# Group-norm and gating stage of the RWKV branch (finish_rwkv): head pairs handled two per loop trip, with doubled buffers and all eight PSUM banks

A Trainium2 kernel in raw Bass, reviewed for correctness before it was run.

## The reference

~~~python
import jax
import jax.numpy as jnp
from jax import lax
import numpy as np
D_MODEL = 1024
BATCH = 1
SEQ = 1024
DEPTH = 1
HEAD_DIM = 64
N_Q_HEADS = 8
N_KV_HEADS = 2
Q_PER_KV = N_Q_HEADS // N_KV_HEADS
ATTN_WIDTH = N_Q_HEADS * HEAD_DIM
ATTN_KV_WIDTH = N_KV_HEADS * HEAD_DIM
ATTN_COLS = ATTN_WIDTH + 2 * ATTN_KV_WIDTH
WINDOW = 128
ATTN_BLOCK = 128
ROPE_THETA = 10000.0
N_RWKV_HEADS = 8
RWKV_WIDTH = N_RWKV_HEADS * HEAD_DIM
DECAY_RANK = 32
ICLR_RANK = 32
GATE_RANK = 96
RWKV_COLS = 3 * RWKV_WIDTH + 2 * DECAY_RANK + 2 * ICLR_RANK + GATE_RANK
IN_COLS = ATTN_COLS + RWKV_COLS
MIX_WIDTH = ATTN_WIDTH + RWKV_WIDTH
RWKV_GN_EPS = 64e-5
PEER_HEADS = 8
PEER_NKEYS = 128
PEER_EXPERTS = PEER_NKEYS * PEER_NKEYS
PEER_QDIM = 256
PEER_HALF = PEER_QDIM // 2
PEER_TOPK = 16
PEER_CHUNK = 128
LN_EPS = 1e-5
DEEPNORM_ALPHA = (2.0 * DEPTH) ** 0.25
DEEPNORM_BETA = (8.0 * DEPTH) ** -0.25
kernel_name = 'hybrid_attn_rwkv7_peer_encoder_layer'
def layer_norm(x, g, b):
    xf = x.astype(jnp.float32)
    mu = jnp.mean(xf, -1, keepdims=True)
    var = jnp.mean(jnp.square(xf - mu), -1, keepdims=True)
    y = (xf - mu) * lax.rsqrt(var + LN_EPS) * g.astype(jnp.float32) + b.astype(jnp.float32)
    return y.astype(x.dtype)
def rotary(t):
    s = t.shape[1]
    pos = jnp.arange(s, dtype=jnp.float32)
    inv_freq = ROPE_THETA ** (-jnp.arange(0, HEAD_DIM, 2, dtype=jnp.float32) / HEAD_DIM)
    ang = pos[:, None] * inv_freq[None, :]
    ang = jnp.concatenate([ang, ang], -1)[:, None, :]
    tf = t.astype(jnp.float32)
    t1, t2 = jnp.split(tf, 2, -1)
    rot = jnp.concatenate([-t2, t1], -1)
    return (tf * jnp.cos(ang) + rot * jnp.sin(ang)).astype(t.dtype)
def banded_window_attention(q, k, v, sink):
    b, s = q.shape[:2]
    nb = s // ATTN_BLOCK
    qb = q.reshape(b, nb, ATTN_BLOCK, N_KV_HEADS, Q_PER_KV, HEAD_DIM)
    def neighbours(t):
        tp = jnp.pad(t, ((0, 0), (ATTN_BLOCK, ATTN_BLOCK), (0, 0), (0, 0)))
        tb = tp.reshape(b, nb + 2, ATTN_BLOCK, N_KV_HEADS, HEAD_DIM)
        return jnp.concatenate([tb[:, :-2], tb[:, 1:-1], tb[:, 2:]], axis=2)
    kw = neighbours(k)
    vw = neighbours(v)
    logits = jnp.einsum('bnqhgd,bnkhd->bnhgqk', qb, kw).astype(jnp.float32) * (HEAD_DIM ** -0.5)
    qpos = jnp.arange(s).reshape(nb, ATTN_BLOCK)
    kpos = (jnp.arange(nb)[:, None] - 1) * ATTN_BLOCK + jnp.arange(3 * ATTN_BLOCK)[None, :]
    valid = ((jnp.abs(qpos[:, :, None] - kpos[:, None, :]) <= WINDOW)
             & (kpos[:, None, :] >= 0) & (kpos[:, None, :] < s))
    logits = jnp.where(valid[None, :, None, None], logits, -1e30)
    sink_l = sink.astype(jnp.float32).reshape(N_KV_HEADS, Q_PER_KV)[None, None, :, :, None, None]
    m = jnp.maximum(jnp.max(logits, -1, keepdims=True), sink_l)
    e = jnp.exp(logits - m)
    probs = e / (jnp.sum(e, -1, keepdims=True) + jnp.exp(sink_l - m))
    out = jnp.einsum('bnhgqk,bnkhd->bnqhgd', probs.astype(v.dtype), vw)
    return out.reshape(b, s, ATTN_WIDTH)
def centred_token_shift(p, mu_prev, mu_next):
    zero = jnp.zeros_like(p[:, :1])
    p_prev = jnp.concatenate([zero, p[:, :-1]], 1)
    p_next = jnp.concatenate([p[:, 1:], zero], 1)
    return p + mu_prev * (p_prev - p) + mu_next * (p_next - p)
def wkv7_step(state, inp):
    r, w, k, v, kk, a = inp
    sa = jnp.einsum('bhvk,bhk->bhv', state, -kk)
    state = (state * w[:, :, None, :]
             + sa[..., :, None] * (kk * a)[:, :, None, :]
             + v[..., :, None] * k[:, :, None, :])
    y = jnp.einsum('bhvk,bhk->bhv', state, r)
    return state, y
def wkv7_scan(r, w, k, v, kk, a, reverse):
    def tm(t):
        return jnp.moveaxis(t, 1, 0)
    s0 = jnp.zeros((r.shape[0], N_RWKV_HEADS, HEAD_DIM, HEAD_DIM), jnp.float32)
    _, y = lax.scan(wkv7_step, s0, (tm(r), tm(w), tm(k), tm(v), tm(kk), tm(a)), reverse=reverse)
    return jnp.moveaxis(y, 0, 1)
def rwkv7_bidirectional(p, mu_prev, mu_next, w0, w2, a0, a2, g2, k_k, k_a, r_k, lnx_g, lnx_b):
    f32 = jnp.float32
    b, s, _ = p.shape
    p = centred_token_shift(p.astype(f32), mu_prev.astype(f32), mu_next.astype(f32))
    cuts = np.cumsum([RWKV_WIDTH, RWKV_WIDTH, RWKV_WIDTH, 2 * DECAY_RANK, 2 * ICLR_RANK]).tolist()
    r, k, v, wd, ad, gd = jnp.split(p, cuts, -1)
    wd = wd.reshape(b, s, 2, DECAY_RANK)
    ad = ad.reshape(b, s, 2, ICLR_RANK)
    w_log = -jax.nn.softplus(-(w0.astype(f32) + jnp.einsum('bsdr,drc->bsdc', jnp.tanh(wd), w2.astype(f32)))) - 0.5
    decay = jnp.exp(-jnp.exp(w_log))
    a = jax.nn.sigmoid(a0.astype(f32) + jnp.einsum('bsdr,drc->bsdc', ad, a2.astype(f32)))
    g = jax.nn.sigmoid(gd) @ g2.astype(f32)
    def heads(t):
        return t.reshape(t.shape[:-1] + (N_RWKV_HEADS, HEAD_DIM))
    kk = heads(k * k_k.astype(f32))
    kk = kk * lax.rsqrt(jnp.maximum(jnp.sum(jnp.square(kk), -1, keepdims=True), 1e-24))
    k_dir = k[:, :, None, :] * (1.0 + (a - 1.0) * k_a.astype(f32))
    rh = heads(r)
    vh = heads(v)
    y = (wkv7_scan(rh, heads(decay[:, :, 0]), heads(k_dir[:, :, 0]), vh, kk, heads(a[:, :, 0]), False)
         + wkv7_scan(rh, heads(decay[:, :, 1]), heads(k_dir[:, :, 1]), vh, kk, heads(a[:, :, 1]), True))
    mu = jnp.mean(y, -1, keepdims=True)
    var = jnp.mean(jnp.square(y - mu), -1, keepdims=True)
    y = ((y - mu) * lax.rsqrt(var + RWKV_GN_EPS)).reshape(b, s, RWKV_WIDTH)
    y = y * lnx_g.astype(f32) + lnx_b.astype(f32)
    k_mean = heads(0.5 * (k_dir[:, :, 0] + k_dir[:, :, 1]))
    bonus = jnp.sum(rh * k_mean * r_k.astype(f32), -1, keepdims=True) * vh
    return (y + bonus.reshape(b, s, RWKV_WIDTH)) * g
def peer_ffn(h, wq, keys, u, v):
    b, s, d = h.shape
    t = b * s
    ht = h.reshape(t, d)
    q = (ht @ wq).reshape(t, PEER_HEADS, 2, PEER_HALF).astype(jnp.float32)
    sc = jnp.einsum('thpc,hpnc->thpn', q, keys.astype(jnp.float32))
    s1, i1 = lax.top_k(sc[:, :, 0], PEER_TOPK)
    s2, i2 = lax.top_k(sc[:, :, 1], PEER_TOPK)
    cand = (s1[..., :, None] + s2[..., None, :]).reshape(t, PEER_HEADS, PEER_TOPK * PEER_TOPK)
    cs, ci = lax.top_k(cand, PEER_TOPK)
    idx = (jnp.take_along_axis(i1, ci // PEER_TOPK, -1) * PEER_NKEYS
           + jnp.take_along_axis(i2, ci % PEER_TOPK, -1))
    gate = jax.nn.softmax(cs, -1).astype(h.dtype)
    n_chunks = t // PEER_CHUNK
    n_sel = PEER_HEADS * PEER_TOPK
    def chunk(args):
        hc, ic, gc = args
        z = jnp.einsum('cd,ced->ce', hc, u[ic])
        return jnp.einsum('ce,ced->cd', gc * jax.nn.gelu(z, approximate=False), v[ic])
    y = lax.map(chunk, (ht.reshape(n_chunks, PEER_CHUNK, d),
                        idx.reshape(n_chunks, PEER_CHUNK, n_sel),
                        gate.reshape(n_chunks, PEER_CHUNK, n_sel)))
    return y.reshape(b, s, d)
def setup_inputs(seed: int = 0) -> dict:
    key = jax.random.key(seed)
    ks = jax.random.split(key, 26)
    f32 = jnp.float32
    L = DEPTH
    def nrm(k, shape, scale):
        return jax.random.normal(k, shape, f32) * scale
    x = nrm(ks[0], (BATCH, SEQ, D_MODEL), 1.0)
    col_scale = jnp.ones((IN_COLS,), f32)
    col_scale = col_scale.at[ATTN_WIDTH + ATTN_KV_WIDTH:ATTN_COLS].set(DEEPNORM_BETA)
    col_scale = col_scale.at[ATTN_COLS + 2 * RWKV_WIDTH:ATTN_COLS + 3 * RWKV_WIDTH].set(DEEPNORM_BETA)
    w_in = nrm(ks[1], (L, D_MODEL, IN_COLS), D_MODEL ** -0.5) * col_scale
    mu_prev = jax.random.uniform(ks[2], (L, RWKV_COLS), f32, 0.0, 0.4)
    mu_next = jax.random.uniform(ks[3], (L, RWKV_COLS), f32, 0.0, 0.4)
    w0 = jax.random.uniform(ks[4], (L, 2, RWKV_WIDTH), f32, -4.0, 1.0)
    w2 = nrm(ks[5], (L, 2, DECAY_RANK, RWKV_WIDTH), 0.3 * DECAY_RANK ** -0.5)
    a0 = nrm(ks[6], (L, 2, RWKV_WIDTH), 0.5)
    a2 = nrm(ks[7], (L, 2, ICLR_RANK, RWKV_WIDTH), ICLR_RANK ** -0.5)
    g2 = nrm(ks[8], (L, GATE_RANK, RWKV_WIDTH), GATE_RANK ** -0.5)
    k_k = 0.85 + nrm(ks[9], (L, RWKV_WIDTH), 0.05)
    k_a = 1.0 + nrm(ks[10], (L, RWKV_WIDTH), 0.05)
    r_k = nrm(ks[11], (L, N_RWKV_HEADS, HEAD_DIM), 0.1)
    lnx_g = 1.0 + nrm(ks[12], (L, RWKV_WIDTH), 0.05)
    lnx_b = nrm(ks[13], (L, RWKV_WIDTH), 0.02)
    sink = nrm(ks[14], (L, N_Q_HEADS), 0.5)
    w_out = nrm(ks[15], (L, MIX_WIDTH, D_MODEL), DEEPNORM_BETA * MIX_WIDTH ** -0.5)
    ln1_g = 1.0 + nrm(ks[16], (L, D_MODEL), 0.05)
    ln1_b = nrm(ks[17], (L, D_MODEL), 0.02)
    peer_wq = nrm(ks[18], (L, D_MODEL, PEER_HEADS * PEER_QDIM), D_MODEL ** -0.5)
    peer_keys = nrm(ks[19], (L, PEER_HEADS, 2, PEER_NKEYS, PEER_HALF), PEER_HALF ** -0.5)
    peer_u = nrm(ks[20], (L, PEER_EXPERTS, D_MODEL), DEEPNORM_BETA * D_MODEL ** -0.5)
    peer_v = nrm(ks[21], (L, PEER_EXPERTS, D_MODEL), DEEPNORM_BETA)
    ln2_g = 1.0 + nrm(ks[22], (L, D_MODEL), 0.05)
    ln2_b = nrm(ks[23], (L, D_MODEL), 0.02)
    return {'x': x, 'w_in': w_in, 'mu_prev': mu_prev, 'mu_next': mu_next,
            'w0': w0, 'w2': w2, 'a0': a0, 'a2': a2, 'g2': g2,
            'k_k': k_k, 'k_a': k_a, 'r_k': r_k, 'lnx_g': lnx_g, 'lnx_b': lnx_b,
            'sink': sink, 'w_out': w_out, 'ln1_g': ln1_g, 'ln1_b': ln1_b,
            'peer_wq': peer_wq, 'peer_keys': peer_keys, 'peer_u': peer_u, 'peer_v': peer_v,
            'ln2_g': ln2_g, 'ln2_b': ln2_b}
def reference(x, w_in, mu_prev, mu_next, w0, w2, a0, a2, g2, k_k, k_a, r_k, lnx_g, lnx_b,
              sink, w_out, ln1_g, ln1_b, peer_wq, peer_keys, peer_u, peer_v, ln2_g, ln2_b):
    b, s, _ = x.shape
    h = x
    for l in range(DEPTH):
        proj = h @ w_in[l]
        q, k, v, pr = jnp.split(proj, [ATTN_WIDTH, ATTN_WIDTH + ATTN_KV_WIDTH, ATTN_COLS], -1)
        q = rotary(q.reshape(b, s, N_Q_HEADS, HEAD_DIM))
        k = rotary(k.reshape(b, s, N_KV_HEADS, HEAD_DIM))
        v = v.reshape(b, s, N_KV_HEADS, HEAD_DIM)
        y_attn = banded_window_attention(q, k, v, sink[l])
        y_rwkv = rwkv7_bidirectional(pr, mu_prev[l], mu_next[l], w0[l], w2[l], a0[l], a2[l], g2[l],
                                     k_k[l], k_a[l], r_k[l], lnx_g[l], lnx_b[l]).astype(h.dtype)
        mix = jnp.concatenate([y_attn, y_rwkv], -1) @ w_out[l]
        h = layer_norm(DEEPNORM_ALPHA * h + mix, ln1_g[l], ln1_b[l])
        f = peer_ffn(h, peer_wq[l], peer_keys[l], peer_u[l], peer_v[l])
        h = layer_norm(DEEPNORM_ALPHA * h + f, ln2_g[l], ln2_b[l])
    return h
_drawn_inputs = setup_inputs
def setup_inputs(seed=0):
    import zlib
    import numpy as np
    out = dict(_drawn_inputs(seed))
    spreads = {}
    factors = {'w2': 5.252,
     'k_k': 4.673,
     'k_a': 2.955,
     'lnx_g': 3.531,
     'lnx_b': 5.66,
     'sink': 8.0,
     'ln2_b': 2.913}
    for name, (base, spread) in spreads.items():
        noise = np.random.default_rng([zlib.crc32(name.encode()), seed]).standard_normal(out[name].shape)
        drawn = base * np.exp(spread * noise) if base else spread * noise
        out[name] = jnp.asarray(drawn.astype(out[name].dtype))
    for name, factor in factors.items():
        out[name] = (out[name] * factor).astype(out[name].dtype)
    return out
~~~

## The kernel before

This version passed the check below.

Parts that the change does not touch are left out, as marked.

~~~python
from contextlib import ExitStack
import numpy as np
import concourse.bass as bass
from concourse import mybir
F32 = mybir.dt.float32
U32 = mybir.dt.uint32
ALU = mybir.AluOpType
ACT = mybir.ActivationFunctionType
AX = mybir.AxisListType
ds = bass.ds
P = 128
SEQ = 1024
D = 1024
KT = D // P
TT = SEQ // P
HD = 64
NH = 8
HP = NH // 2
CH = 64
NC = SEQ // CH
XS = 5
NFT = 14
NAT = 6
WIN = 3 * P
PADDED = SEQ + 2 * P
ALPHA = 2.0 ** 0.25
DECAY = float(np.exp(-0.5))
GN_EPS = 64e-5
LN_EPS = 1e-5
NEG = -1e30
PH = 8
NK = 128
TOPK = 16
NSEL = PH * TOPK
GRP = 8
NG = NSEL // GRP
WQ_LOADS = 1 + KT // 2
HALF = 512
W0F, W0B, A0F, A0B, KKS, KA, RK, LNG, LNB, KAC = range(10)
NPAR = 9
def allocator(nc, ctx, prefix=""):
    def sb(name, shape, dtype=F32):
        return ctx.enter_context(nc.sbuf_tensor(prefix + name, list(shape), dtype))
    return sb
class Semaphores:
# ... lines 46 to 48 left out
    def __call__(self, name, from_zero=False):
        s = self.ctx.enter_context(self.nc.semaphore(self.prefix + name))
# ... lines 51 to 66 left out
def project(nc, banks, x_t, w_tiles, xT, feat, at, mu):
    total = NFT + NAT
    with ExitStack() as ctx:
# ... lines 70 to 125 left out
        def _(dve):
            dve.wait_ge(mu_in, seen(32))
            dve.tensor_tensor(m0, mp, mn, ALU.add).then_inc(links, 1)
            dve.wait_ge(links, seen(1))
            dve.tensor_scalar(m0, m0, -1.0, 1.0, ALU.mult, ALU.add).then_inc(links, 1)
            dve.wait_ge(links, seen(2))
            def shift(f, j, b):
                def new(a, n):
# ... lines 134 to 136 left out
                for h in range(2):
                    dve.wait_ge(copied[b][h], seen(j + 1))
                dve.tensor_scalar(new(0, SEQ), old(0, SEQ), m0[:, ds(f, 1)], None, ALU.mult).then_inc(links, 1)
                dve.wait_ge(links, seen(2 * f + 3))
                dve.scalar_tensor_tensor(new(1, SEQ - 1), old(0, SEQ - 1), mp[:, ds(f, 1)],
                                         new(1, SEQ - 1), ALU.mult, ALU.add).then_inc(links, 1)
                dve.wait_ge(links, seen(2 * f + 4))
                dve.scalar_tensor_tensor(new(0, SEQ - 1), old(1, SEQ - 1), mn[:, ds(f, 1)],
                                         new(0, SEQ - 1), ALU.mult, ALU.add).then_inc(shifted, 1)
            copies(dve, 1, dve.tensor_copy, shift)
def attend(nc, banks, at, mixT, consts, rope, masks, sink, perm, attended):
    ident = consts["ident"]
    with ExitStack() as ctx:
# ... lines 150 to 221 left out
        with nc.Block() as block:
# ... lines 223 to 244 left out
            def _(pe):
                def block_of(n, qs, ks, vs):
                    pe.wait_ge(staged, seen(3 * n + 3))
                    for p in range(4):
                        for s in range(2):
                            pe.wait_ge(masked, seen(8 * n + 2 * p + s - 3 if p >= 2 else 8 * n))
                            pe.matmul(banks[2 * (p % 2) + s][:, 0:WIN], qs[s * HD:(s + 1) * HD, p, :],
                                      ks[s * HD:(s + 1) * HD, :], start=True, stop=True
                                      ).then_inc(logits, 1)
                    for p in range(4):
# ... lines 255 to 262 left out
                        for s in range(2):
# ... lines 264 to 267 left out
                            for c in range(3):
                                last = pe.matmul(banks[6 + p % 2][s * HD:(s + 1) * HD, 0:P],
                                                 vs[:, c * P + s * HD:c * P + (s + 1) * HD],
                                                 pT[:, s, c * P:(c + 1) * P], start=(c == 0), stop=(c == 2))
                        last.then_inc(out_done, 1)
# ... lines 273 to 276 left out
            def _(dve):
                with dve.Fori(0, TT) as n:
                    for q in range(2):
                        hs = slice(4 * q, 4 * q + 4)
                        base = 21 + 8 * n + 2 * q
                        for i in range(4 * q, 4 * q + 4):
                            dve.wait_ge(logits, seen(8 * n + i + 1))
                            dve.wait_ge(turnd, seen(8 * n))
                            dve.scalar_tensor_tensor(lg[:, i, :], banks[i % 4][:, 0:WIN], HD ** -0.5,
                                                     mask[:, ds(n, 1), :].rearrange("p a k -> p (a k)"),
                                                     ALU.mult, ALU.add).then_inc(masked, 1)
                        dve.wait_ge(masked, seen(8 * n + 4 * q + 4))
                        dve.tensor_reduce(st[:, 0, hs], lg[:, hs], AX.X, ALU.max).then_inc(chain, 1)
# ... lines 290 to 295 left out
                    for q in range(2):
                        hs = slice(4 * q, 4 * q + 4)
                        base = 21 + 8 * n + 4 + 2 * q
                        dve.wait_ge(expd, seen(10 * n + 5 * q + 5))
                        dve.tensor_tensor(st[:, 5, hs], st[:, 5, hs], st[:, 4, hs], ALU.add).then_inc(chain, 1)
                        dve.wait_ge(chain, seen(base + 1))
                        dve.reciprocal(st[:, 0, hs], st[:, 5, hs]).then_inc(chain, 1)
                        dve.wait_ge(chain, seen(base + 2))
                        for i in range(4 * q, 4 * q + 4):
# ... lines 305 to 324 left out
def prepare_chunks(nc, ps, feat, consts, low_rank, params, chunks, gates):
    ones = consts["ones"]
    with ExitStack() as ctx:
        sb, sem = allocator(nc, ctx, "pc_"), Semaphores(nc, ctx, "pc_")
        lr = sb("lr", [P, 5, P])
        par_all = sb("par_all", [P, HP, NPAR])
        par = sb("par", [P, NPAR + 1])
        reset = sb("reset", [P, SEQ])
        sg = [sb(f"sg{d}", [P, SEQ]) for d in range(2)]
# ... lines 334 to 338 left out
        X = sb("X", [P, SEQ])
        Y = sb("Y", [P, SEQ])
        E = sb("E", [P, SEQ])
        half = sb("half", [P, NC])
        nxt = sb("nxt", [P, 2, NC])
        st = [sb(f"st{d}", [P, NC, XS, CH]) for d in range(2)]
        names = ("par_in lr_in scans_ready ranks keyed squared summed rooted links xy exps gate_in "
                 "kd_made gated staged_v written sigs floored bonus_in bonus_sum bonus_out g_prod g_out")
        (par_in, lr_in, scans_ready, ranks, keyed, squared, summed, rooted, links, xy, exps, gate_in,
         kd_made, gated, staged_v, written, sigs, floored, bonus_in, bonus_sum, bonus_out, g_prod,
         g_out) = (sem(n) for n in names.split())
        apart = sem("apart")
# ... lines 351 to 354 left out
        slots = feat[:].rearrange("p (f t) -> p f t", t=SEQ)
        def slot(f, hp):
            return feat[:, ds((f + hp) * SEQ, SEQ)]
        def by_chunk(t):
            return t[:].rearrange("p (c t) -> p c t", t=CH)
        @block.sync
        def _(sp):
            sp.dma_start(par_all[:], params).then_inc(par_in, 16)
            with sp.Fori(0, HP) as hp:
                sp.wait_ge(g_prod, seen(hp))
                sp.sem_inc(apart, 1)
# ... lines 366 to 374 left out
            for d in range(2):
                sp.wait_ge(stored[d], seen(2 * 16 * HP))
        @block.tensor
        def _(pe):
            with pe.Fori(0, HP) as hp:
                pe.wait_ge(lr_in, seen(16 * hp + 16))
                pe.wait_ge(g_out, seen(hp))
                pe.wait_ge(bonus_out, seen(hp))
                pe.wait_ge(floored, seen(hp))
                for x in range(4):
                    for h in range(2):
# ... lines 386 to 388 left out
                    last.then_inc(ranks, 1)
                pe.wait_ge(squared, seen(hp + 1))
                pe.wait_ge(sigs, seen(4 * hp + 4))
                for h in range(2):
# ... lines 393 to 406 left out
        def _(pool):
            pool.memset(reset[:], 1.0).then_inc(scans_ready, 1)
            pool.wait_ge(scans_ready, seen(1))
            pool.memset(by_chunk(reset)[:, :, 0:1], 0.0).then_inc(scans_ready, 1)
            with pool.Fori(0, HP) as hp:
                for d in range(2):
                    pool.wait_ge(stored[d], seen(32 * hp))
                    pool.sem_inc(apart, 1)
                    pool.tensor_copy(st[d][:, :, 4, :],
                                     slot(8, hp).rearrange("p (c t) -> p c t", t=CH)).then_inc(staged_v, 1)
        @block.scalar
        def _(act):
            with act.Fori(0, HP) as hp:
                act.wait_ge(written, seen(hp + 1))
                act.activation(kk[:], slot(4, hp), ACT.Copy, scale=par[:, KKS:KKS + 1]).then_inc(keyed, 1)
                act.wait_ge(keyed, seen(hp + 1))
                act.activation(nrm[:], kk[:], ACT.Square).then_inc(squared, 1)
                for x, (to, col) in enumerate(((sg[0], W0F), (sg[1], W0B), (a[0], A0F), (a[1], A0B))):
                    act.wait_ge(ranks, seen(4 * hp + x + 1))
                    act.activation(to[:], ps[:, 2 * x * HALF:(2 * x + 2) * HALF], ACT.Sigmoid,
                                   bias=par[:, col:col + 1]).then_inc(sigs, 1)
                act.wait_ge(sigs, seen(4 * hp + 4))
                for d in range(2):
                    act.activation(kd[d][:], a[d][:], ACT.Identity, scale=par[:, KA:KA + 1],
                                   bias=par[:, KAC:KAC + 1]).then_inc(kd_made, 1)
                act.wait_ge(floored, seen(hp + 1))
                act.activation(nrm[:], nrm[:], ACT.Sqrt).then_inc(rooted, 1)
                for d in range(2):
                    act.wait_ge(gate_in, seen(2 * hp + d + 1))
# ... lines 436 to 449 left out
                act.wait_ge(bonus_in, seen(hp + 1))
                act.copy(slot(0, hp), ps[:, 4 * HALF:6 * HALF]).then_inc(g_out, 1)
        @block.vector
        def _(dve):
            per_pair = 14
            n = [0]
            dve.wait_ge(par_in, seen(16))
            dve.wait_ge(scans_ready, seen(2))
            with dve.Fori(0, HP) as hp:
                def link(ins):
                    n[0] += 1
                    ins.then_inc(links, 1)
                    dve.wait_ge(links, seen(hp * per_pair + n[0]))
                k, r, v = slot(4, hp), slot(0, hp), slot(8, hp)
                dve.wait_ge(bonus_out, seen(hp))
                link(dve.tensor_copy(par[:, 0:NPAR], par_all[:, ds(hp, 1), :].rearrange("p a c -> p (a c)")))
                dve.tensor_scalar(par[:, KAC:KAC + 1], par[:, KA:KA + 1], -1.0, 1.0, ALU.mult, ALU.add
                                  ).then_inc(written, 1)
                dve.wait_ge(written, seen(hp + 1))
                dve.wait_ge(summed, seen(hp + 1))
                dve.tensor_scalar(nrm[:], ps[:, 0:2 * HALF], 1e-24, None, ALU.max).then_inc(floored, 1)
                dve.wait_ge(rooted, seen(hp + 1))
                link(dve.reciprocal(nrm[:], nrm[:]))
                link(dve.tensor_tensor(kk[:], kk[:], nrm[:], ALU.mult))
                for d in range(2):
                    dve.wait_ge(sigs, seen(4 * hp + 4))
                    link(dve.tensor_tensor_scan(cs[:], reset[:], sg[d][:], 0.0, ALU.mult, ALU.add))
                    link(dve.tensor_scalar(half[:], by_chunk(cs)[:, :, CH - 1], 0.5, None, ALU.mult))
                    dve.wait_ge(gated, seen(2 * hp + d))
                    a0, b0 = (0, 1) if d == 0 else (1, 0)
                    dve.tensor_tensor(nxt[:, d, a0:a0 + NC - 1], half[:, 0:NC - 1], half[:, 1:NC], ALU.add)
                    edge = NC - 1 if d == 0 else 0
                    dve.tensor_copy(nxt[:, d, edge:edge + 1], half[:, edge:edge + 1]).then_inc(gate_in, 1)
                    link(dve.tensor_tensor(by_chunk(X), by_chunk(cs),
                                           half[:].unsqueeze(2).broadcast_to([P, NC, CH]), ALU.subtract))
                    dve.tensor_tensor(Y[:], X[:], sg[d][:], ALU.subtract).then_inc(xy, 1)
                    dve.wait_ge(kd_made, seen(2 * hp + d + 1))
                    link(dve.tensor_tensor(kd[d][:], kd[d][:], k, ALU.mult))
                    link(dve.tensor_tensor(a[d][:], a[d][:], kk[:], ALU.mult))
                    eA, eR = (Y, X) if d == 0 else (X, Y)
                    dve.wait_ge(exps, seen(6 * hp + 3 * d + 3))
# ... lines 491 to 499 left out
                    dve.wait_ge(staged[d], seen(4 * hp + 4))
                link(dve.tensor_tensor(kd[0][:], kd[0][:], kd[1][:], ALU.add))
                dve.scalar_tensor_tensor(X[:], kd[0][:], par[:, RK:RK + 1], r, ALU.mult, ALU.mult
                                         ).then_inc(bonus_in, 1)
                dve.wait_ge(bonus_sum, seen(hp + 1))
                dve.wait_ge(staged_v, seen(2 * hp + 2))
                dve.scalar_tensor_tensor(v, ps[:, 2 * HALF:4 * HALF], 0.5, v, ALU.mult, ALU.mult
                                         ).then_inc(bonus_out, 1)
            assert n[0] == per_pair
def run_chunks(nc, ps, feat, mixT, consts, chunks, gates, tri, tri_l):
    ident = consts["ident"]
    G = 2 * HP
    LEVELS = 5
    with ExitStack() as ctx:
# ... lines 514 to 541 left out
        block = ctx.enter_context(nc.Block())
        loads = 16 * 2 * (1 + 2 * HP)
        def bank(n, k=1):
            return ps[:, n * HALF:(n + k) * HALF]
        def pairs(ap, w=CH):
            return ap.rearrange("p (g c) -> p g c", c=w)
        def blocks(ap, s):
            rows = ap[s * HD:(s + 1) * HD]
            return rows if ap.shape[2] == CH else rows[:, :, s * CH:(s + 1) * CH]
        def atleast(eng, sem, value):
# ... lines 552 to 565 left out
        def _(sp):
# ... lines 567 to 569 left out
            def load(t, back, b):
                for d in range(2):
                    of = chunks[d, ds(back if d else t, 1)].rearrange("o p (h x t) -> p (o h) x t", x=XS, t=CH)
                    sp.dma_start(stk[b][:, d * HP:(d + 1) * HP], of[:, :, 0:3]).then_inc(loaded[b], 16)
                    for s in range(2):
                        for h in range(HP):
                            sp.dma_start(dia[b][s * HD:(s + 1) * HD, d * HP + h, :, s * CH:(s + 1) * CH],
                                         of[s * HD:(s + 1) * HD, h, 1:5]).then_inc(loaded[b], 16)
            for b in range(2):
                load(b, NC - 1 - b, b)
# ... lines 580 to 685 left out
        def _(dve):
            dve.wait_ge(consts_in, seen(48))
            dve.wait_ge(cleared, seen(1))
            def tri_of(rows, x):
                return tri_s[rows, :, x, :].unsqueeze(2).broadcast_to([rows.stop - rows.start, 2, HP, CH])
            def tril_of(rows):
                return tril_s[rows].unsqueeze(2).broadcast_to([rows.stop - rows.start, 2, HP, CH])
            def by_dir(ap):
                return ap.rearrange("p (d h) c -> p d h c", d=2)
            def part(base, x):
                return bank(base, 2).rearrange("p (d h x c) -> p d h x c", d=2, x=2, c=CH)[:, :, :, x, :]
            every = slice(0, P)
            halves = [slice(s * HD, (s + 1) * HD) for s in range(2)]
            def mask_products(t, b):
                dve.wait_ge(made, seen(4 * t + 1))
# ... lines 701 to 709 left out
                last.then_inc(seeded, 1)
                dve.tensor_tensor(x_s[:], nt_s[:], eye[:].unsqueeze(1).broadcast_to([P, G, CH]), ALU.add
                                  ).then_inc(xadded, 1)
                dve.wait_ge(made, seen(4 * t + 3))
# ... lines 714 to 723 left out
            def add_level(t, k):
                dve.wait_ge(xprod, seen(LEVELS * t + k))
                dve.wait_ge(xadded, seen(LEVELS * t + k))
                if k < LEVELS:
                    dve.tensor_tensor(x_s[:], x_s[:], pairs(bank(4)), ALU.add).then_inc(xadded, 1)
                    return
                for s in range(2):
                    last = dve.tensor_tensor(blocks(x_d, s), blocks(x_s, s), pairs(bank(4))[halves[s]], ALU.add)
                last.then_inc(x_ready, 1)
            def step(t, b, prepares, advances):
# ... lines 734 to 747 left out
                if advances:
                    dve.tensor_copy(gs[:, 0:HP].unsqueeze(2), gates[:, 0, :, ds(p, 1)]).then_inc(gs_ready, 1)
                    dve.tensor_copy(gs[:, HP:G].unsqueeze(2), gates[:, 1, :, ds(NC - 1 - p, 1)]
                                    ).then_inc(gs_ready, 1)
                    dve.wait_ge(s_made, seen(p + 1))
# ... lines 753 to 764 left out
        def _(act):
            halves = [slice(s * HD, (s + 1) * HD) for s in range(2)]
            def keep_squares(t, k):
                act.wait_ge(squares, seen(LEVELS * t + k))
                for s in range(2):
                    last = act.copy(blocks(l_d, s), pairs(bank(1))[halves[s]])
                last.then_inc(l_dia, 1)
                if k < LEVELS:
                    act.copy(l_s[:], pairs(bank(1))).then_inc(l_stk, 1)
            def step(t, b, prepares, advances):
                p = t - 1
                if prepares:
                    act.wait_ge(made, seen(4 * t + 4))
                    act.copy(v_d[b], pairs(bank(5, 2), P))
                    for s in range(2):
                        last = act.copy(blocks(v_s[b], s), pairs(bank(5, 2), P)[halves[s], :, s * CH:(s + 1) * CH])
                    last.then_inc(v_ready, 1)
                    act.wait_ge(turned, seen(2 * t + 1))
                    act.copy(b_d[b], pairs(bank(2, 2), P)).then_inc(natural, 1)
                    act.wait_ge(turned, seen(2 * t + 2))
                    act.copy(k_d[b], pairs(bank(5, 2), P)).then_inc(natural, 1)
                    keep_squares(t, 1)
                    keep_squares(t, 2)
                if advances:
                    act.wait_ge(u_made, seen(p + 1))
                    for s in range(2):
                        last = act.copy(blocks(u_d, s), pairs(bank(3))[halves[s]])
                    last.then_inc(u_dia, 1)
                    act.copy(u_s[:], pairs(bank(3))).then_inc(u_copied, 1)
                if prepares:
                    keep_squares(t, 3)
                if advances:
                    act.wait_ge(y_made, seen(p + 1))
                    act.copy(feat[:].rearrange("p (f t) -> p f t", t=SEQ)[:, 4:8, ds(p * CH, CH)],
                             pairs(bank(5))[:, 0:HP])
                    act.copy(mixT[:, 4:8, ds((NC - 1) * CH - p * CH, CH)], pairs(bank(5))[:, HP:G]
                             ).then_inc(y_copied, 1)
                if prepares:
                    keep_squares(t, 4)
                    keep_squares(t, 5)
            steps(act, step)
def finish_rwkv(nc, ps, feat, mixT, consts, params):
    ones = consts["ones"]
    with ExitStack() as ctx:
        sb, sem = allocator(nc, ctx, "fr_"), Semaphores(nc, ctx, "fr_")
        par_all = sb("par_all", [P, HP, NPAR])
        par = sb("par", [P, NPAR])
        y = sb("y", [P, SEQ])
        sq = sb("sq", [P, SEQ])
        names = "par_in links added mean_made centred squared var_made floored rooted"
        (par_in, links, added, mean_made, centred, squared, var_made, floored,
         rooted) = (sem(n) for n in names.split())
        sem.start()
        block = ctx.enter_context(nc.Block())
        def slot(f, hp):
            return feat[:, ds((f + hp) * SEQ, SEQ)]
        def mixed(hp):
            return mixT[:].rearrange("p k t -> p (k t)")[:, ds((4 + hp) * SEQ, SEQ)]
        @block.sync
        def _(sp):
            sp.dma_start(par_all[:], params).then_inc(par_in, 16)
            sp.wait_ge(par_in, seen(16))
        def head_sums(pe, base, of, done):
            for h in range(2):
                last = pe.matmul(ps[:, (base + h) * HALF:(base + h + 1) * HALF], ones[:],
                                 of[:, h * HALF:(h + 1) * HALF], start=True, stop=True)
            last.then_inc(done, 1)
        @block.tensor
        def _(pe):
            with pe.Fori(0, HP) as hp:
                pe.wait_ge(added, seen(hp + 1))
                head_sums(pe, 0, y, mean_made)
                pe.wait_ge(squared, seen(hp + 1))
                head_sums(pe, 2, sq, var_made)
        @block.scalar
        def _(act):
            with act.Fori(0, HP) as hp:
                act.wait_ge(centred, seen(hp + 1))
                act.activation(sq[:], y[:], ACT.Square).then_inc(squared, 1)
                act.wait_ge(floored, seen(hp + 1))
                act.activation(sq[:], sq[:], ACT.Sqrt).then_inc(rooted, 1)
        @block.vector
        def _(dve):
            per_pair = 6
            dve.wait_ge(par_in, seen(16))
            with dve.Fori(0, HP) as hp:
                n = [0]
                def link(ins):
                    n[0] += 1
                    ins.then_inc(links, 1)
                    dve.wait_ge(links, seen(hp * per_pair + n[0]))
                link(dve.tensor_copy(par[:], par_all[:, ds(hp, 1), :].rearrange("p a c -> p (a c)")))
                dve.tensor_tensor(y[:], slot(4, hp), mixed(hp), ALU.add).then_inc(added, 1)
                dve.wait_ge(mean_made, seen(hp + 1))
                dve.wait_ge(added, seen(hp + 1))
                dve.scalar_tensor_tensor(y[:], ps[:, 0:2 * HALF], -1.0 / HD, y[:], ALU.mult, ALU.add
                                         ).then_inc(centred, 1)
                dve.wait_ge(var_made, seen(hp + 1))
                dve.tensor_scalar(sq[:], ps[:, 2 * HALF:4 * HALF], 1.0 / HD, GN_EPS, ALU.mult, ALU.add
                                  ).then_inc(floored, 1)
                dve.wait_ge(rooted, seen(hp + 1))
                link(dve.reciprocal(sq[:], sq[:]))
                link(dve.tensor_tensor(y[:], y[:], sq[:], ALU.mult))
                link(dve.tensor_scalar(y[:], y[:], par[:, LNG:LNG + 1], par[:, LNB:LNB + 1], ALU.mult, ALU.add))
                link(dve.tensor_tensor(y[:], y[:], slot(8, hp), ALU.add))
                link(dve.tensor_tensor(mixed(hp), y[:], slot(0, hp), ALU.mult))
                assert n[0] == per_pair
class Norm:
    def __init__(self, sb, sem, name, apart):
        self.parts = sb(name + "_parts", [P, 2, 6])
        self.stat = sb(name + "_stat", [P, 4])
        self.summed, self.rooted = sem(name + "_summed"), sem(name + "_rooted")
        self.apart = apart
    def on_vector(self, dve, link, t, g, b, count):
        for h in range(2):
            last = dve.bn_stats(self.parts[:, h, :], t[:, h * HALF:(h + 1) * HALF])
        link(last)
        dve.sem_inc(self.apart, 1)
        link(dve.bn_aggr(self.stat[:, 0:2], self.parts[:]))
        dve.tensor_scalar(self.stat[:, 2:3], self.stat[:, 1:2], LN_EPS, None, ALU.add).then_inc(self.summed, 1)
        dve.wait_ge(self.rooted, seen(count + 1))
        link(dve.reciprocal(self.stat[:, 2:3], self.stat[:, 3:4]))
        link(dve.tensor_scalar(t[:], t[:], self.stat[:, 0:1], self.stat[:, 2:3], ALU.subtract, ALU.mult))
        link(dve.tensor_tensor(t[:], t[:], g[:], ALU.mult))
        return dve.tensor_tensor(t[:], t[:], b[:], ALU.add)
    LINKS = 5
    def on_scalar(self, act, count):
        act.wait_ge(self.summed, seen(count + 1))
        act.activation(self.stat[:, 3:4], self.stat[:, 2:3], ACT.Sqrt).then_inc(self.rooted, 1)
def mix_and_norm(nc, ps, mixT, consts, x, w_out, ln, attended, hidden, prefetch):
    with ExitStack() as ctx:
        sb, sem = allocator(nc, ctx, "mx_"), Semaphores(nc, ctx, "mx_")
        w = sb("w", [P, KT, D])
        lhs = [sb(f"lhs{b}", [P, KT, P]) for b in range(2)]
        xt = [sb(f"xt{b}", [P, D]) for b in range(4)]
        t = [sb(f"t{b}", [P, D]) for b in range(2)]
        g_b = [sb(n, [P, D]) for n in ("g", "b")]
        w_in, ln_in, staged, product, links, summed, normed, mix_in, apart = (
            sem(n) for n in "w_in ln_in staged product links summed normed mix_in apart".split())
        x_in = [sem(f"x_in{b}") for b in range(4)]
        stored = [sem(f"stored{b}", from_zero=True) for b in range(2)]
        norm = Norm(sb, sem, "ln", apart)
        sem.start()
        block = ctx.enter_context(nc.Block())
        @block.sync
        def _(sp):
            sp.dma_start(mixT[:, 0:4, :], attended).then_inc(mix_in, 16)
            sp.dma_start(w[:], w_out).then_inc(w_in, 16)
            for i in range(4):
                sp.dma_start(xt[i][:], x[i * P:(i + 1) * P, :]).then_inc(x_in[i], 16)
            for i in range(2):
                sp.dma_start(g_b[i][:], ln[i].partition_broadcast(P)).then_inc(ln_in, 16)
# ... lines 917 to 961 left out
        def _(dve):
            dve.wait_ge(ln_in, seen(32))
            n = [0]
            def tile(i, b, nth, linked):
                def link(ins):
                    n[0] += 1
                    ins.then_inc(links, 1)
                    dve.wait_ge(links, seen(linked + n[0]))
                m = b % 2
                dve.wait_ge(x_in[b], seen(16 * nth + 16))
# ... lines 972 to 974 left out
                dve.scalar_tensor_tensor(t[m][:], xt[b][:], ALPHA, ps[:, 2 * m * HALF:(2 * m + 2) * HALF],
                                         ALU.mult, ALU.add).then_inc(summed, 1)
                dve.wait_ge(summed, seen(i + 1))
                norm.on_vector(dve, link, t[m], *g_b, i).then_inc(normed, 1)
            for b in range(4):
                tile(b, b, 0, 0)
# ... lines 981 to 984 left out
def retrieve_experts(nc, ps, mixT, consts, hidden, wq, ky, wq_in, u, v, ln, out):
    ident = consts["ident"]
    with ExitStack() as ctx:
# ... lines 988 to 1020 left out
        (iota_made, h_in, h_turned, h_kept, q_made, q_copied, q_turned, qT_copied, sc_made, sc_copied, sc_used,
         steps, chosen, expd, gated, links) = (sem(n) for n in (
             "iota_made h_in h_turned h_kept q_made q_copied q_turned qT_copied sc_made sc_copied sc_used "
             "steps chosen expd gated links").split())
        u_in = [sem(f"u_in{j}", from_zero=True) for j in range(GRP)]
        v_in = [sem(f"v_in{j}", from_zero=True) for j in range(GRP)]
# ... lines 1027 to 1034 left out
        QUERY, TURN, SCORE, HIDDEN = 2, 3, 4, 5
# ... lines 1036 to 1220 left out
        def _(dve):
# ... lines 1222 to 1224 left out
            def choose(c, e):
# ... lines 1226 to 1252 left out
                step(dve.tensor_tensor(cand[:], s16[:, 0, :].unsqueeze(2).broadcast_to([P, TOPK, TOPK]),
                                       s16[:, 1, :].unsqueeze(1).broadcast_to([P, TOPK, TOPK]), ALU.add))
                step(top16([cand[:].rearrange("p a b -> p (a b)")], [best[:]], [at[:]]))
                dve.tensor_scalar(part[:, 0], at[:], 4, None, ALU.logical_shift_right)
# ... lines 1257 to 1263 left out
                step(dve.tensor_tensor(hot[:], hot[:], f16[:].unsqueeze(2).broadcast_to([P, 2, TOPK, TOPK]),
                                       ALU.mult))
                step(dve.tensor_reduce(row[:], hot[:], AX.X, ALU.add))
                dve.scalar_tensor_tensor(idx[:, ds((PH * c + e) * TOPK, TOPK)], row[:, 0], float(NK), row[:, 1],
                                         ALU.mult, ALU.add).then_inc(chosen, 1)
                assert n[0] == per_head, n[0]
            def before(i, c):
                dve.wait_ge(h_in, seen(16 * i + 16))
# ... lines 1272 to 1276 left out
            def head(i, e, c):
                for b in range(2):
                    if i is not None:
                        n = NG * i + 2 * e + b
                        for j in range(GRP):
                            dve.wait_ge(u_in[j], 16 * n + 16)
                            dve.tensor_tensor_reduce(rows_u[:, j, :], rows_u[:, j, :], hc[:], 1.0, 0.0,
                                                     ALU.mult, ALU.add, z[:, b, j:j + 1]).then_inc(u_read[j], 1)
                        dve.wait_ge(bent, seen(n + 1))
                        dve.tensor_tensor(wt[:, b, :], act_z[:, b, :],
# ... lines 1287 to 1290 left out
            def after(i, c):
                n = [0]
                tile = 0 if i is None else i + 1
                def link(ins):
                    n[0] += 1
                    ins.then_inc(links, 1)
                    dve.wait_ge(links, seen(per_tile * tile - (Norm.LINKS if i is not None else 0) + n[0]))
                if c is not None:
                    gates = gate[:, ds(c * NSEL, NSEL)].rearrange("p (h k) -> p h k", k=TOPK)
                    dve.wait_ge(expd, seen(c + 1))
                    link(dve.tensor_reduce(total[:, 0, :], gates, AX.X, ALU.add))
                    link(dve.reciprocal(total[:, 1, :], total[:, 0, :]))
                    dve.tensor_tensor(gates, gates, total[:, 1, :].unsqueeze(2).broadcast_to([P, PH, TOPK]),
                                      ALU.mult).then_inc(gated, 1)
                    dve.wait_ge(gated, seen(c + 1))
                if i is not None:
                    dve.wait_ge(copied, seen(i + 1))
                    norm.on_vector(dve, link, t, *g_b, i).then_inc(normed, 1)
            tiles(dve, head, before, after)
def program(nc, x, x_t, w_tiles, rope, masks, sink, perm, mu, low_rank, params, tri, tri_l, eye, ident_in,
            ones_in, w_out, ln1, wq, keys, u, v, ln2, out):
    with ExitStack() as ctx:
        sb = allocator(nc, ctx)
        ps = ctx.enter_context(nc.psum_tensor("ps", [P, 8 * HALF], F32))
# ... lines 1315 to 1318 left out
        chunks = nc.dram_tensor("chunks", [2, NC, P, HP * XS * CH], F32, kind="Internal").ap()
        attended = nc.dram_tensor("attended", [P, 4, SEQ], F32, kind="Internal").ap()
        consts = {"ident": ident, "ones": ones, "eye": eye}
        consts_in = ctx.enter_context(nc.semaphore("consts_in"))
# ... lines 1323 to 1328 left out
        with ExitStack() as mixer:
            msb = allocator(nc, mixer)
            feat = msb("feat", [P, 16 * SEQ])
            with ExitStack() as attention:
# ... lines 1333 to 1337 left out
                attend(nc, banks, at, mixT, consts, rope, masks, sink, perm, attended)
            gates = msb("gates", [P, 2, HP, NC])
            prepare_chunks(nc, ps, feat, consts, low_rank, params, chunks, gates)
            run_chunks(nc, ps, feat, mixT, consts, chunks, gates, tri, tri_l)
            finish_rwkv(nc, ps, feat, mixT, consts, params)
        hidden = nc.dram_tensor("hidden", [SEQ, D], F32, kind="Internal").ap()
        wq_s = sb("wq_s", [P, KT, 2 * PH * P])
        keys_s = sb("keys_s", [P, 2 * PH, NK])
        wq_in = ctx.enter_context(nc.semaphore("wq_in"))
# ... lines 1347 to 1352 left out
def constants():
    f = np.float32
    pos = np.arange(SEQ, dtype=f)
    inv = f(10000.0) ** (-np.arange(0, HD, 2, dtype=f) / f(HD))
    ang = np.concatenate([pos[:, None] * inv[None, :]] * 2, -1).astype(f)
    cos, sin = np.cos(ang).T, np.sin(ang).T.copy()
    sin[:HD // 2] *= -1
    rope = np.stack([np.tile(cos, (2, 1)), np.tile(sin, (2, 1))]).astype(f)
    perm = np.zeros((P, P), f)
    for m in range(P):
        perm[m // HD * HD + (m % HD + HD // 2) % HD, m] = 1
    q, k = np.arange(P)[:, None], np.arange(WIN)[None] - P
    masks = np.zeros((P, TT, WIN), f)
# ... lines 1366 to 1370 left out
    tri_l = np.stack([j > t, j < t], 1).astype(f)
    pair = np.kron(np.eye(2, dtype=f), np.ones((HD, HD), f))
    return {"rope": rope, "masks": masks, "perm": perm, "tri": np.tile(tri, (2, 1, 1, 1)),
            "tri_l": np.tile(tri_l, (2, 1, 1)), "eye": np.tile(np.eye(CH, dtype=f), (2, 1)),
            "ident_in": np.eye(P, dtype=f), "ones_in": pair}
def layouts(inp):
    f = np.float32
    o = {"x": inp["x"][0]}
    o["x_t"] = np.ascontiguousarray(inp["x"][0].T.reshape(KT, P, SEQ).transpose(1, 0, 2))
    attn = (NH + 2 * 2) * HD
    n_rwkv = inp["mu_prev"].shape[-1]
    pair_cols = [c for p in range(NH // 2) for s in range(2) for c in range((4 * s + p) * HD, (4 * s + p + 1) * HD)]
    order = list(range(attn, attn + n_rwkv)) + [-1] * (NFT * P - n_rwkv) + pair_cols + list(range(NH * HD, attn))
    w = np.concatenate([inp["w_in"][0], np.zeros((D, 1), f)], 1)[:, order]
    o["w_tiles"] = np.ascontiguousarray(w.reshape(KT, P, NFT + NAT, P).transpose(2, 1, 0, 3))
    mu = np.zeros((2, NFT * P), f)
    mu[0, :n_rwkv], mu[1, :n_rwkv] = inp["mu_prev"][0], inp["mu_next"][0]
    o["mu"] = np.ascontiguousarray(mu.reshape(2, NFT, P).transpose(0, 2, 1))
    lr = np.zeros((HP, P, 5, P), f)
    for hp in range(HP):
        c = slice(hp * P, hp * P + P)
        for n, part in enumerate((inp["w2"][0, 0], inp["w2"][0, 1], inp["a2"][0, 0], inp["a2"][0, 1])):
# ... lines 1393 to 1395 left out
    cols = [inp["w0"][0, 0], inp["w0"][0, 1], inp["a0"][0, 0], inp["a0"][0, 1], inp["k_k"][0], inp["k_a"][0],
            inp["r_k"][0].reshape(-1), inp["lnx_g"][0], inp["lnx_b"][0]]
    o["params"] = np.stack([c.reshape(HP, P).T for c in cols], -1)
    o["sink"] = inp["sink"][0].reshape(2, NH // 2).T.reshape(-1)
    rows = pair_cols + list(range(NH * HD, 2 * NH * HD))
    o["w_out"] = np.ascontiguousarray(inp["w_out"][0][rows].reshape(KT, P, D).transpose(1, 0, 2))
    o["ln1"] = np.stack([inp["ln1_g"][0], inp["ln1_b"][0]])
# ... lines 1403 to 1407 left out
_ORDER = ["x", "x_t", "w_tiles", "rope", "masks", "sink", "perm", "mu", "low_rank", "params", "tri", "tri_l",
          "eye", "ident_in", "ones_in", "w_out", "ln1", "wq", "keys", "u", "v", "ln2"]
def kernel(**inputs):
# ... lines 1411 to 1416 left out
    for name in _ORDER:
        a = arrays[name] = np.ascontiguousarray(arrays[name])
        args.append(nc.dram_tensor("in_" + name, a.shape, mybir.dt.from_np(a.dtype), kind="ExternalInput").ap())
    args.append(nc.dram_tensor("out_y", (SEQ, D), F32, kind="ExternalOutput").ap())
# ... lines 1421 to 1424 left out
~~~

## The change

The stage normalises each head pair's summed scan output, adds the bonus and multiplies by the gate. Before, one pair at a time bounced between DVE, PE and ACT, so each engine idled while the others worked. Now each trip handles two pairs stage by stage, with `par`, `y` and `sq` in two copies and PSUM banks 0-3 for one pair and 4-7 for the other. One pair's matmuls and activations can then run under the other pair's vector work.

~~~diff
--- before.py
+++ after.py
@@ -807,11 +807,11 @@
     ones = consts["ones"]
     with ExitStack() as ctx:
         sb, sem = allocator(nc, ctx, "fr_"), Semaphores(nc, ctx, "fr_")
         par_all = sb("par_all", [P, HP, NPAR])
-        par = sb("par", [P, NPAR])
-        y = sb("y", [P, SEQ])
-        sq = sb("sq", [P, SEQ])
+        par = [sb(f"par{b}", [P, NPAR]) for b in range(2)]
+        y = [sb(f"y{b}", [P, SEQ]) for b in range(2)]
+        sq = [sb(f"sq{b}", [P, SEQ]) for b in range(2)]
         names = "par_in links added mean_made centred squared var_made floored rooted"
         (par_in, links, added, mean_made, centred, squared, var_made, floored,
          rooted) = (sem(n) for n in names.split())
         sem.start()
@@ -830,46 +830,57 @@
                                  of[:, h * HALF:(h + 1) * HALF], start=True, stop=True)
             last.then_inc(done, 1)
         @block.tensor
         def _(pe):
-            with pe.Fori(0, HP) as hp:
-                pe.wait_ge(added, seen(hp + 1))
-                head_sums(pe, 0, y, mean_made)
-                pe.wait_ge(squared, seen(hp + 1))
-                head_sums(pe, 2, sq, var_made)
+            with pe.Fori(0, HP // 2) as j:
+                for b in range(2):
+                    pe.wait_ge(added, seen(2 * j + b + 1))
+                    head_sums(pe, 4 * b, y[b], mean_made)
+                for b in range(2):
+                    pe.wait_ge(squared, seen(2 * j + b + 1))
+                    head_sums(pe, 4 * b + 2, sq[b], var_made)
         @block.scalar
         def _(act):
-            with act.Fori(0, HP) as hp:
-                act.wait_ge(centred, seen(hp + 1))
-                act.activation(sq[:], y[:], ACT.Square).then_inc(squared, 1)
-                act.wait_ge(floored, seen(hp + 1))
-                act.activation(sq[:], sq[:], ACT.Sqrt).then_inc(rooted, 1)
+            with act.Fori(0, HP // 2) as j:
+                for b in range(2):
+                    act.wait_ge(centred, seen(2 * j + b + 1))
+                    act.activation(sq[b][:], y[b][:], ACT.Square).then_inc(squared, 1)
+                for b in range(2):
+                    act.wait_ge(floored, seen(2 * j + b + 1))
+                    act.activation(sq[b][:], sq[b][:], ACT.Sqrt).then_inc(rooted, 1)
         @block.vector
         def _(dve):
-            per_pair = 6
+            per_two = 12
             dve.wait_ge(par_in, seen(16))
-            with dve.Fori(0, HP) as hp:
+            with dve.Fori(0, HP // 2) as j:
                 n = [0]
                 def link(ins):
                     n[0] += 1
                     ins.then_inc(links, 1)
-                    dve.wait_ge(links, seen(hp * per_pair + n[0]))
-                link(dve.tensor_copy(par[:], par_all[:, ds(hp, 1), :].rearrange("p a c -> p (a c)")))
-                dve.tensor_tensor(y[:], slot(4, hp), mixed(hp), ALU.add).then_inc(added, 1)
-                dve.wait_ge(mean_made, seen(hp + 1))
-                dve.wait_ge(added, seen(hp + 1))
-                dve.scalar_tensor_tensor(y[:], ps[:, 0:2 * HALF], -1.0 / HD, y[:], ALU.mult, ALU.add
-                                         ).then_inc(centred, 1)
-                dve.wait_ge(var_made, seen(hp + 1))
-                dve.tensor_scalar(sq[:], ps[:, 2 * HALF:4 * HALF], 1.0 / HD, GN_EPS, ALU.mult, ALU.add
-                                  ).then_inc(floored, 1)
-                dve.wait_ge(rooted, seen(hp + 1))
-                link(dve.reciprocal(sq[:], sq[:]))
-                link(dve.tensor_tensor(y[:], y[:], sq[:], ALU.mult))
-                link(dve.tensor_scalar(y[:], y[:], par[:, LNG:LNG + 1], par[:, LNB:LNB + 1], ALU.mult, ALU.add))
-                link(dve.tensor_tensor(y[:], y[:], slot(8, hp), ALU.add))
-                link(dve.tensor_tensor(mixed(hp), y[:], slot(0, hp), ALU.mult))
-                assert n[0] == per_pair
+                    dve.wait_ge(links, seen(j * per_two + n[0]))
+                for b in range(2):
+                    hp = 2 * j + b
+                    link(dve.tensor_copy(par[b][:], par_all[:, ds(hp, 1), :].rearrange("p a c -> p (a c)")))
+                    dve.tensor_tensor(y[b][:], slot(4, hp), mixed(hp), ALU.add).then_inc(added, 1)
+                for b in range(2):
+                    dve.wait_ge(mean_made, seen(2 * j + b + 1))
+                    dve.wait_ge(added, seen(2 * j + b + 1))
+                    dve.scalar_tensor_tensor(y[b][:], ps[:, 4 * b * HALF:(4 * b + 2) * HALF], -1.0 / HD, y[b][:],
+                                             ALU.mult, ALU.add).then_inc(centred, 1)
+                for b in range(2):
+                    dve.wait_ge(var_made, seen(2 * j + b + 1))
+                    dve.tensor_scalar(sq[b][:], ps[:, (4 * b + 2) * HALF:(4 * b + 4) * HALF], 1.0 / HD, GN_EPS,
+                                      ALU.mult, ALU.add).then_inc(floored, 1)
+                for b in range(2):
+                    hp = 2 * j + b
+                    dve.wait_ge(rooted, seen(hp + 1))
+                    link(dve.reciprocal(sq[b][:], sq[b][:]))
+                    link(dve.tensor_tensor(y[b][:], y[b][:], sq[b][:], ALU.mult))
+                    link(dve.tensor_scalar(y[b][:], y[b][:], par[b][:, LNG:LNG + 1], par[b][:, LNB:LNB + 1],
+                                           ALU.mult, ALU.add))
+                    link(dve.tensor_tensor(y[b][:], y[b][:], slot(8, hp), ALU.add))
+                    link(dve.tensor_tensor(mixed(hp), y[b][:], slot(0, hp), ALU.mult))
+                assert n[0] == per_two
 class Norm:
     def __init__(self, sb, sem, name, apart):
         self.parts = sb(name + "_parts", [P, 2, 6])
         self.stat = sb(name + "_stat", [P, 4])
~~~

## The check

The check is the build for the chip, then a run in the instruction-level simulator with its race detector on. The run must end, and the outputs must be finite and agree with the reference within bounds. The ways it can end:

A. it passes
B. a data race: two accesses to the same memory (SBUF, PSUM or DRAM) that nothing orders, a PSUM bank conflict among them
C. a semaphore race: a wait that different increments can meet, or an increment or clear that is not ordered with a wait and can change what the wait sees
D. deadlock or hang: instructions wait on each other for ever, whether the build finds the cycle, the simulator stops, or the run times out
E. NaN or inf turns up in an output or on the way
F. wrong values: finite, but they differ from the reference by more than the check allows
G. a read of memory that was never written or still holds another tile's data, or an access out of bounds
H. the build refuses the kernel: no space, an operand or instruction that the hardware rules do not allow, or a check of the builder such as low-precision accumulation
I. the chip stops the program with an error

## The review, before the run

**Counts.** There are two trips, `Fori(0, HP // 2)`.
- `added`, `mean_made`, `centred`, `squared`, `var_made`, `floored` and `rooted` each gain two per trip. Their waits ask for `2 * j + b + 1`, or `hp + 1` with `hp = 2 * j + b`, giving 1, 2, 3, 4.
- `links` gains 2 from the `par` copies and 2 × 5 from the tails. That is 12, equal to `per_two` and asserted.

**Increments not waited between.** `added` can reach 2j+2 before PE waits for 2j+1. Both increments come from DVE in program order. The passing kernel relies on the same shape: `masked` in `attend`, and `kd_made` in `prepare_chunks`, which rises twice with nothing between. Inside this working block, no semaphore has two incrementing engines.

**Deadlock.**
- PE needs `added` 1 and 2, which DVE issues before waiting on PE.
- ACT squares both pairs before it waits on `floored`, so PE's wait for `squared` 2j+2 does not depend on DVE's `floored`.
- DVE issues both `centred` increments before it waits on `var_made`.
- The order is acyclic.

**`y[b]`.**
- The DVE sum is ordered to PE by `added`. The in-place centring waits on both `mean_made` and `added`, closing PE's read and DVE's own write.
- ACT's Square waits on `centred`. The later DVE multiply follows `rooted`, which comes from ACT after that Square.
- In trip 1, `y[b]` is rewritten only after trip 0's linked final product.

**`sq[b]`.**
- The writers alternate: ACT Square, `squared`, PE read, `var_made`, DVE `tensor_scalar`, `floored`, ACT Sqrt, `rooted`, DVE reciprocal.
- Trip 1's Square follows `centred`, which DVE raises after its linked reads of trip 0.
- The two copies never mix; every access uses the same `b`.

**`par[b]`.** Each copy is linked before use. The next overwrite follows the linked `tensor_scalar` that read it.

**PSUM.**
- `head_sums(pe, 4 * b, ...)` fills banks 0-1 or 4-5, and DVE reads `4 * b * HALF:(4 * b + 2) * HALF`.
- The variance base `4 * b + 2` fills 2-3 or 6-7, and DVE reads `(4 * b + 2) * HALF:(4 * b + 4) * HALF`. The top end is 4096, exactly the width of `ps`.
- Overlaps are PE on 4-5 while DVE reads 0-1, PE on 2-3 while DVE reads 4-5, and PE on 6-7 while DVE reads 2-3. These are always different banks, which the Trainium skill's PSUM page allows. ACT touches no PSUM here.
- Every matmul has `start=True`, so old contents of banks 4-7 are irrelevant.
- Trip 1 rewrites a bank only after `added` or `squared`, both downstream of DVE's earlier read.

**Phase boundaries.** Banks 4-6 and 8 KiB more SBUF now overlap `run_chunks` storage. DVE here already read `slot(4, hp)`, written by ACT in that earlier block, so the block boundary already had to order engines. At the exit, the last users of `y[1]` and `sq[1]` are all waited on by DVE.

**Space.** `feat` is 64 KiB, `mixT` 32 KiB and the four working tiles 16 KiB per partition. `prepare_chunks` holds far more over the same base.

**Indices and build.** `hp` is now an affine expression. `(8 + hp) * SEQ` peaks at 11 × 1024 inside 16 × 1024, and `ds(hp, 1)` peaks at 3 of 4. Expressions such as `(PH * c + e) * TOPK` and `NC - 1 - p` are already used as offsets. Each dynamic operand follows the same kind of wait as before.

**Numerics.** The operations, constants and per-pair order are unchanged. `mixed(hp)` is read before it is overwritten, and pairs use disjoint slots.

**Least trust.** The new use of banks 4-7 straight after `run_chunks`, whose closing waits are not all shown, deserves the least trust, followed by register use for the extra dynamic offsets. The existing cross-block reads close the first. Larger DVE loops elsewhere make the second unlikely.

A 90%, B 4%, C 1%, D 1%, E 0.5%, F 1%, G 0.5%, H 1.5%, I 0.5%.

Forecast: A.

## The result

The version passed the check.

## Which parts matter

Each of these was run through the same check:

- the change without its part at lines 811 to 813 (from `par = sb("par", [P, NPAR])`) of the kernel before: was refused by the build ("AssertionError: assertion failed: bass.cur_block.is_none() /   line 1432, in kernel: program(nc, *args) /   line 1353, in program: finish_rwkv(nc, ps, feat, mixT, consts, params)")
- the change without its part at lines 855 to 871 (from `dve.wait_ge(links, seen(hp * per_pair + n[0]))`) of the kernel before: was refused by the build ("AssertionError: assertion failed: bass.cur_block.is_none() /   line 1425, in kernel: program(nc, *args) /   line 1346, in program: finish_rwkv(nc, ps, feat, mixT, consts, params)")

## Why

The result settles that the version builds, ends, raises no race report and agrees with the reference. The orderings below are read from `finish_rwkv`, which is printed whole.

**PSUM.** One trip now has two pairs in flight. `head_sums(pe, 4 * b, y[b], mean_made)` puts the mean sums in banks 0-1 and 4-5, and base `4 * b + 2` puts the variance sums in 2-3 and 6-7. PE can write 4-5 while DVE centres pair 0 out of 0-1, and those are different banks. Without the `4 * b`, pair 1's mean matmuls would write banks 0-1 with nothing ordering them after DVE's read for pair 0, since PE waits only on `added` there (not run).

**Bank reuse in the second trip.** PE waits for `added` 3 before it rewrites banks 0-1. DVE raises that only after the first trip's tail, which waited on `rooted` for both pairs. `rooted` follows `floored`, and `floored` follows `var_made`. `var_made` follows `squared`, and `squared` follows `centred`. So all of DVE's PSUM reads of the first trip are complete.

**The two copies of `y`.** DVE forms both sums before it waits for `mean_made`. With one `y`, the second sum would overwrite it while PE may still be reading the first (not run). With `y[b]`, the centring waits on both `mean_made` and `added`, which cover PE's read and DVE's own earlier write.

**`sq[b]`.** Its accesses take turns through a closed chain: ACT Square, PE sum, DVE `tensor_scalar`, ACT Sqrt, DVE reciprocal. Each hand-over has its semaphore: `squared`, `var_made`, `floored`, `rooted`. The tail is linked, so the next trip's Square, gated on `centred`, comes after the last read of `sq[b]`.

**Order of the waits.** In code order, PE waits for both values of `added` before its first variance sum. DVE issues both `added` increments before its first wait on PE in the trip, so no cycle closes there. Had DVE kept the old one-pair-at-a-time body under the new PE loop, PE would wait for `added` 2 ahead of the variance sum of pair 0. DVE would wait for `var_made` 1 ahead of issuing `added` 2, and both would stop (not run).

**Counts.** The seven hand-over semaphores gain two per trip and are waited at `2 * j + b + 1`, giving 1 to 4 over two trips. `links` gains 2 for the `par` copies plus 10 for the tails, which is 12. `per_two = 12` and `assert n[0] == per_two` hold the trip offset to that number. Without that assertion, an offset left at 6 would let the second trip's early link waits pass on the first trip's increments (not run).

**Numerics.** The operations, constants and per-pair order are the same as before, so the arithmetic itself gives no reason for the values to change; a wrong order, offset or bank still could have changed them.

**The runs with a part left out.** Both were refused by the build with `assertion failed: bass.cur_block.is_none()`. Without the lists, the body still indexes `par[b]`, `y[b]` and `sq[b]`. Without the new vector body, the old lines use `hp` and `per_pair`, which the new loop no longer defines. The assertion fits an error raised while the block was open, but the message does not name that error. These runs show that the parts need each other to build; they test no ordering.

**Not settled.** The closing waits of `run_chunks` are not all printed, so the first use of banks 4-7 rests on the block boundary or on waits not shown. The version before already needed one of these when DVE read `slot(4, hp)`, and it passed. Whether the overlap saves time is not shown.

## On a chip

The pass comes from one simulator run with its race detector on. On a chip, two engines in one bank and quadrant at the same time raise a collision error and can return wrong data (the Trainium skill, PSUM page), and here the code's separate banks and semaphore waits rule that out within the stage. That the two-pair order is faster on hardware rests on nothing shown.

## The review in hindsight

The forecast was right. A step that carried much of it was the PSUM one: listing which banks PE writes while DVE reads ("PE on 4-5 while DVE reads 0-1, PE on 2-3 while DVE reads 4-5, and PE on 6-7 while DVE reads 2-3"). It then showed that "Trip 1 rewrites a bank only after `added` or `squared`, both downstream of DVE's earlier read."

The deadlock step was also sound, because it placed both `added` increments ahead of DVE's first wait on PE, and both Squares ahead of ACT's first wait on `floored`.

The place named as least trusted, banks 4-7 straight after `run_chunks`, was closed by an inference from the earlier version's cross-block read. The pass agrees with that inference but does not isolate it.

## What to carry to other kernels

When a loop is changed to carry two items per trip, list every buffer and PSUM bank that one item still holds when the other begins, and give each its own copy. Check that all engines took on a compatible stage order: an engine that waits for both items early needs its partner to issue both before waiting back for work that the engine issues after those waits. Recount the increments per trip, and keep an assertion on the per-trip number in the wait offset.
